# A change to a kernel

A Trainium2 kernel in Tile. Each change is traced through the code before it is run; then its result is given, and at the end why.

## The inputs

From the reference program:

~~~python
D_MODEL = 1024
BATCH = 1
SEQ = 256
DEPTH = 1
DEC_BATCH = 1
DEC_SEQ = 1024
PAST_LEN = 128
N_META = 16
GRID_W = 64
HEAD_DIM = 64
ATTN_WIDTH = D_MODEL // 2
N_Q_HEADS = ATTN_WIDTH // HEAD_DIM
N_KV_HEADS = N_Q_HEADS // 4
Q_PER_KV = N_Q_HEADS // N_KV_HEADS
KV_WIDTH = N_KV_HEADS * HEAD_DIM
FOURIER_WIDTH = D_MODEL // 2
N_FOURIER_GROUPS = 4
FOURIER_GROUP = FOURIER_WIDTH // N_FOURIER_GROUPS
D_FF = -(-(8 * D_MODEL) // (3 * 256)) * 256
IN_WIDTH = ATTN_WIDTH + 2 * KV_WIDTH + FOURIER_WIDTH + 2 * D_MODEL
ROPE_AXIS_DIM = HEAD_DIM // 2
ROPE_THETA = 10000.0
Q_BLOCK = 128
EPS = 1e-6
kernel_name = "hybrid_fnet_gqa_axial_rope_encoder"
_drawn_inputs = setup_inputs
def setup_inputs(seed: int = 0) -> dict:
    key = jax.random.key(seed)
    ks = jax.random.split(key, 14)
    def w(k, shape, fan_in, extra=1.0):
        return jax.random.normal(k, shape, jnp.float32) * (fan_in ** -0.5) * extra
    def gain(k, shape):
        return 1.0 + 0.02 * jax.random.normal(k, shape, jnp.float32)
    return {
        "x_prompt": jax.random.normal(ks[0], (BATCH, SEQ, D_MODEL), jnp.float32),
        "x_sample": jax.random.normal(ks[1], (DEC_BATCH, DEC_SEQ, D_MODEL), jnp.float32),
        "meta_tokens": jax.random.normal(ks[2], (N_META, D_MODEL), jnp.float32),
        "norm_mix_g": gain(ks[3], (DEPTH, D_MODEL)),
        "w_in": w(ks[4], (DEPTH, D_MODEL, IN_WIDTH), D_MODEL),
        "q_norm_g": gain(ks[5], (DEPTH, HEAD_DIM)),
        "k_norm_g": gain(ks[6], (DEPTH, HEAD_DIM)),
        "w_attn_o": w(ks[7], (DEPTH, ATTN_WIDTH, D_MODEL), ATTN_WIDTH),
        "w_four_o": w(ks[8], (DEPTH, FOURIER_WIDTH, D_MODEL), FOURIER_WIDTH),
        "w_out": w(ks[9], (DEPTH, D_MODEL, D_MODEL), D_MODEL),
        "norm_ffn_g": gain(ks[10], (DEPTH, D_MODEL)),
        "w_ffn_in": w(ks[11], (DEPTH, D_MODEL, 2 * D_FF), D_MODEL),
        "w_ffn_out": w(ks[12], (DEPTH, D_FF, D_MODEL), D_FF),
        "final_norm_g": gain(ks[13], (D_MODEL,)),
    }
def setup_inputs(seed=0):
    import zlib
    import numpy as np
    out = dict(_drawn_inputs(seed))
    spreads = {}
    factors = {'norm_mix_g': 6.827,
     'q_norm_g': 8.0,
     'k_norm_g': 8.0,
     'norm_ffn_g': 4.168,
     'final_norm_g': 2.739}
    for name, (base, spread) in spreads.items():
        noise = np.random.default_rng([zlib.crc32(name.encode()), seed]).standard_normal(out[name].shape)
        drawn = base * np.exp(spread * noise) if base else spread * noise
        out[name] = __import__('jax').numpy.asarray(drawn.astype(out[name].dtype))
    for name, factor in factors.items():
        out[name] = (out[name] * factor).astype(out[name].dtype)
    return out
~~~

## The kernel

This version passes the check below. Parts that the changes do not touch are left out, as marked.

~~~python
from collections import deque
import numpy as np
import concourse.bacc as bacc
import concourse.bass as bass
import concourse.tile as tile
from concourse import mybir
F32 = mybir.dt.float32
F32R = mybir.dt.float32r
AF = mybir.ActivationFunctionType
ALU = mybir.AluOpType
AX = mybir.AxisListType
PSUM = bass.MemoryType.PSUM
# ... lines 13 to 16 left out
N_META = 16
# ... lines 18 to 20 left out
NKV = 2
# ... lines 22 to 25 left out
SEQ_P = 256
LS = SEQ_S + N_META
LP = SEQ_P + N_META
SCALE = HD ** -0.5
CH_N = (512, 512, 256)
# ... lines 31 to 41 left out
QSTART = 22
KVSTART = 60
# ... lines 44 to 55 left out
class Slots:
# ... lines 57 to 64 left out
    def get(self, name, dtype=F32, where=""):
        best = []
        if self.free:
            best.append((self.free[0][0] + (1 << 30) * (where == "t"), 2, None))
        if where != "s":
            for i, (dt, _, parts) in self.open.items():
                if dt == dtype and parts:
                    best.append((parts[0][0], 0, i))
            if self.free3:
                best.append((self.free3[0][0] + (1 << 29), 1, None))
        _, kind, i = min(best, key=lambda b: b[:2])
        if kind == 2:
            i = self.free.popleft()[1]
            return Slot(("s", i), self.tile(f"slot{i}", 1, dtype, name))
        if kind == 1:
            when, i = self.free3.popleft()
            self.open[i] = dtype, self.tile(f"three{i}", 3, dtype, name), deque((when, j) for j in range(3))
        _, t, parts = self.open[i]
        j = parts.popleft()[1]
        return Slot(("p", i, j), t[:, j * SLOT : (j + 1) * SLOT])
# ... lines 85 to 87 left out
    def put(self, *slots):
        for s in slots:
            self.clock += 1
            kind, i = s.i[:2]
            if kind == "s":
                self.free.append((self.clock, i))
            elif kind == "t":
                self.free3.append((self.clock, i))
            else:
                parts = self.open[i][2]
                parts.append((self.clock, s.i[2]))
                if len(parts) == 3:
                    del self.open[i]
                    self.free3.append((self.clock, i))
# ... lines 102 to 108 left out
def f32(ap):
    return ap.bitcast(F32)
def run_all(gen):
    for _ in gen:
        pass
def weave(main, side, share):
    debt, live = 0.0, True
    for cost in main:
        debt += cost * share
        while live and debt > 0:
            try:
                debt -= next(side)
            except StopIteration:
                live = False
    return live
class Filler:
    def __init__(self, gen):
        self.gen, self.debt, self.live = gen, 0.0, True
    def __call__(self, cost):
# ... lines 128 to 134 stand in the diff
        if self.live:
            run_all(self.gen)
def chain(*gens):
    for g in gens:
        yield from g
class Kernel:
    def __init__(self, tc, nc, a, o, pools):
        self.tc, self.nc, self.a, self.o = tc, nc, a, o
        self.const, self.small, self.dram, big = pools
        self.later = None
        self.sl = Slots(big, N_SLOTS, N_TRIPLES)
# ... lines 146 to 151 left out
        self.gates = [
            [self.dram.tile([P, n], F32, name=f"gate{u}_{i}") for i, n in enumerate(CH_N)]
# ... lines 154 to 158 left out
        self.a_d = [[self.dram.tile([512, n], F32, name=f"a_d{i}{x}") for x in range(2)] for i, n in enumerate(CH_N)]
        self.f_d = self.dram.tile([516, NL], F32, name="f_d")
        self.fo_d = [self.dram.tile([P, 1280], F32, name=f"fo_d{i}") for i in range(8)]
    def split(self, src, n, name, lo_engine=None, where=""):
        nc = self.nc
        hi, lo = self.sl.get(name + "h", F32R, where), self.sl.get(name + "l", F32R, where)
        nc.scalar.copy(hi[:, :n], src[:, :n])
        (lo_engine or nc.gpsimd).tensor_tensor(lo[:, :n], src[:, :n], f32(hi[:, :n]), op=ALU.subtract)
        return hi, lo
    def load_split(self, srcs, n, name, lo_engine=None, where=""):
        raw = self.sl.get(name, F32, where)
        self.nc.sync.dma_start(raw[:, :n], srcs)
        hi, lo = self.split(raw, n, name, lo_engine, where)
        self.sl.put(raw)
        return hi, lo
    def three(self, out, pairs, first=True, last=True):
        mm = self.nc.tensor.matmul
        n = len(pairs)
        for i, ((sh, slo), (mh, ml)) in enumerate(pairs):
            mm(out, sh, mh, start=first and i == 0, stop=False)
            mm(out, sh, ml, start=False, stop=False)
            mm(out, slo, mh, start=False, stop=last and i == n - 1)
    def rstd(self, ss, n, scale, eps, name):
# ... lines 182 to 184 left out
        nc.gpsimd.tensor_scalar(r[:p, 0, :n], ss, scale, eps, op0=ALU.mult, op1=ALU.add)
        nc.gpsimd.tensor_tensor(r[:p, 1, :n], r[:p, 0, :n], self.mhalf[:p, :n], op=ALU.pow)
        return r[:, 1, :]
    def norm(self, x, out, g, rows=P, name=""):
# ... lines 189 to 192 left out
        if g is None:
            nc.vector.tensor_scalar(out[:rows, :D], x[:rows, :D], r[:rows, 0:1], None, op0=ALU.mult)
            return
        nc.vector.scalar_tensor_tensor(
            out[:rows, :D], x[:rows, :D], r[:rows, 0:1], g[:rows, :D], op0=ALU.mult, op1=ALU.mult
# ... lines 198 to 212 left out
    def free_hT(self, t):
        self.sl.put(*t["hi"], *t["lo"])
# ... lines 215 to 219 left out
    def transpose_pair(self, hs, t, off, ps, name, tag="tr"):
# ... lines 221 to 231 left out
    def gained(self, t, ks, lo, hi, pt):
        n = hi - lo
        for part in range(2):
            for j, k in enumerate(ks):
# ... lines 236 to 239 left out
                else:
                    self.nc.vector.scalar_tensor_tensor(l, src, g, f32(h), op0=ALU.mult, op1=ALU.subtract)
    def stage_a(self, ps):
        nc, a, sl = self.nc, self.a, self.sl
        order = [(0, 0), (0, 256), (2, 0), (1, 0), (1, 256)]
        loaded = {}
        def load(i):
            if i >= len(order):
                return
            c, off = order[i]
            src = a["x_prompt"] if c == 2 else a["x_sample"]
            base = off if c == 2 else c * 512 + off
            xs = []
            for j in range(2):
                x = sl.get("x")
                nc.sync.dma_start(x[:, :D], src[base + j * P : base + (j + 1) * P, :])
                xs.append(x)
            loaded[i] = xs
        wf = []
        def load_w():
            if len(wf) < 4:
                wf.append(self.load_split(a["w_f"][len(wf)], D, "wf", nc.vector))
        E = mybir.EngineType
        self.hT = [None, None, None]
        self.fT = [sl.get(f"fT{g}") for g in range(4)]
        self.fTp = [sl.get(f"fTp{g}") for g in range(2)]
        def tiles(i):
            c, off = order[i]
            if self.hT[c] is None:
                self.hT[c] = self.new_hT(c, "hT", 272)
            hs = []
            for x in loaded.pop(i):
# ... lines 272 to 274 left out
                hs.append(h)
            run_all(self.transpose_pair(hs, self.hT[c], off, ps, f"x{i}"))
            sl.put(*hs)
        def meta():
            self.norm(xm, hm, None, N_META, "m")
            pt = ps.tile([P, 512], F32, tag="tr", name="mtr")
            for k in range(KD):
                nc.tensor.transpose(
                    pt[:, k * N_META : (k + 1) * N_META], hm[:N_META, k * P : (k + 1) * P], self.ident[:N_META, :N_META]
                )
            self.gained(self.hT[2], range(KD), 256, 272, pt)
            sl.put(xm, hm)
        def fgemm(c, lo, hi):
            n = hi - lo
            for g in range(4):
                wh, wl = wf[g]
                pf = ps.tile([P, 512], F32, tag="mm", name=f"f{c}_{g}")
                self.three(
                    pf[:, :n],
                    [
                        ((wh[:, k * P : (k + 1) * P], wl[:, k * P : (k + 1) * P]), self.hpair(self.hT[c], k, lo, hi))
# ... lines 296 to 298 left out
                if c < 2:
                    b = N_META + 512 * c + lo
                    nc.scalar.copy(self.fT[g][:, b : b + n], pf[:, :n])
                else:
                    b = (g % 2) * 272
                    fp = self.fTp[g // 2]
                    nc.scalar.copy(fp[:, b + N_META : b + 272], pf[:, :256])
                    nc.vector.tensor_copy(fp[:, b : b + N_META], pf[:, 256:272])
                    nc.vector.tensor_copy(self.fT[g][:, :N_META], pf[:, 256:272])
        load(0)
# ... lines 309 to 314 left out
        with self.tc.manual_schedule(engines={E.PE, E.Activation, E.DVE, E.Pool}):
            x0, x1 = loaded.pop(0)
# ... lines 317 to 319 left out
            nc.vector.scalar_tensor_tensor(
                h1[:, :D], x1[:, :D], 1.0, x1[:, :D], op0=ALU.mult, op1=ALU.mult, accum_out=ss[:, 1:2]
            )
            pg = ps.tile([P, 512], F32, tag="mm", name="gain")
            nc.tensor.transpose(pg[:, :KD], rows[:KD, :P], self.ident[:KD, :KD])
            nc.vector.tensor_copy(self.gcol[:], pg[:, :KD])
            for x, h, i in ((x0, h0, 0), (x1, h1, 1)):
                r = self.rstd(ss[:, i : i + 1], 1, 1.0 / D, EPS, f"x0{i}")
                nc.vector.tensor_scalar(h[:, :D], x[:, :D], r[:, 0:1], None, op0=ALU.mult)
            wf.append(self.split(raw, D, "wf"))
            sl.put(raw, x0, x1, rows)
            self.hT[0] = self.new_hT(0, "hT")
            run_all(self.transpose_pair([h0, h1], self.hT[0], 0, ps, "x0"))
            sl.put(h0, h1)
        load_w()
        load(1)
# ... lines 336 to 338 left out
        load(2)
        xm, hm = sl.get("xm"), sl.get("hm")
        nc.sync.dma_start(xm[:N_META, :D], a["meta_tokens"])
        fgemm(0, 0, 256)
        tiles(2)
        meta()
        load(3)
        fgemm(0, 256, 512)
        tiles(3)
        load(4)
        fgemm(2, 0, 272)
        tiles(4)
        fgemm(1, 0, 512)
# ... lines 352 to 360 stand in the diff
                raws[i] = sl.get("wg")
                nc.sync.dma_start(raws[i][:, :D], a["w_g"][order[i]])
        def need(i, half):
            if i >= len(order):
                return
            if half == 0:
                units[i] = sl.get("wgh", F32R), sl.get("wgl", F32R)
            hi, lo = units[i]
            s = slice(half * 512, (half + 1) * 512)
            nc.scalar.copy(hi[:, s], raws[i][:, s])
            lo_engine.tensor_tensor(lo[:, s], raws[i][:, s], f32(hi[:, s]), op=ALU.subtract)
            if half:
# ... lines 373 to 379 stand in the diff
                work()
            else:
                self.later.append(work)
        load(0)
        need(0, 0)
        need(0, 1)
        load(1)
# ... lines 387 to 394 stand in the diff
                for k in range(KD):
                    s = slice(k * P, (k + 1) * P)
                    self.three(
                        pg[:, :n], [((wh[:, s], wl[:, s]), self.hpair(self.hT[c], k, 0, n))], k == 0, k == KD - 1
                    )
                    if c == chunks[0] and k == 1:
                        do(lambda i=i: need(i + 1, 0))
                    if c == chunks[0] and k == 4:
                        do(lambda i=i: (need(i + 1, 1), load(i + 2)))
                    if k == KD - 1:
                        do(lambda u=u, c=c, n=n, pg=pg: out(u, c, n, pg))
                    yield 3 * n / 2.4
            sl.put(wh, wl)
    def fourier(self, ps):
        nc, a, sl = self.nc, self.a, self.sl
        E = [sl.get(f"fe{j}") for j in range(2)]
        O = [sl.get(f"fo{j}") for j in range(2)]
        Ep, Op = sl.get("fep"), sl.get("fop")
        def fold(src, b, L, e, eb, o, ob, eng):
            h = L // 2
            eng.tensor_tensor(
                e[:, eb + 1 : eb + h], src[:, b + 1 : b + h], src[:, b + L - 1 : b + h : -1], op=ALU.add
            )
            eng.tensor_tensor(
                o[:, ob + 1 : ob + h], src[:, b + 1 : b + h], src[:, b + L - 1 : b + h : -1], op=ALU.subtract
# ... lines 420 to 423 left out
        for g in range(4):
            b = (g % 2) * 521
            fold(self.fT[g], 0, LS, E[g // 2], b, O[g // 2], b, nc.vector)
            fold(self.fTp[g // 2], (g % 2) * 272, LP, Ep, g * 137, Op, g * 137, nc.vector)
# ... lines 428 to 431 left out
        def chan(seq):
# ... lines 433 to 436 left out
            for j in range(nt):
# ... lines 438 to 452 left out
                for base, w, src in ((0, 64, ev[:, :, :64]), (256, 1, ev[:, :, 64:65])):
                    hv = u.v(4, w, b + base)[:m]
                    lv = u.v(4, w, b + 260 + base)[:m]
                    nc.scalar.copy(hv, src)
                    nc.vector.tensor_tensor(lv, src, f32(hv), op=ALU.subtract)
                b = (j % 2) * 512
                u = uo[j // 2]
                nc.scalar.copy(u[:m, b : b + 256], po[:m, :256])
                nc.vector.tensor_tensor(u[:m, b + 256 : b + 512], po[:m, :256], f32(u[:m, b : b + 256]), op=ALU.subtract)
# ... lines 462 to 479 left out
        def u_of(kind, p, uu, j, m):
            if kind == "e":
                return u_e(uu, j, m, p, 0), u_e(uu, j, m, p, 1)
            if kind == "o":
                return u_o(uu, j, m, p, 0), u_o(uu, j, m, p, 1)
            return u_4(uu, j, m, 0), u_4(uu, j, m, 1)
        def store(kind, p, st, lo, n):
            row = {"e": p * P, "o": 256 + p * P, "4": 512}[kind]
            m = 4 if kind == "4" else P
            nc.sync.dma_start(self.f_d[row : row + m, lo : lo + n], st[:m, :n])
        ms = [P, 9]
        for kind, p in kinds:
            rows = 4 if kind == "4" else P
            pf = ps.tile([P, 512], F32, tag="mm", name=f"fp{kind}{p}")
            tb = 2 * NLP if kind == "o" else 0
            self.three(
                pf[:rows, :NLP],
                [
                    (u_of(kind, p, up, j, m), (tp[j][:m, tb : tb + NLP], tp[j][:m, tb + NLP : tb + 2 * NLP]))
# ... lines 499 to 501 left out
            st = self.small.tile([P, 512], F32, tag="stage", name=f"fps{kind}{p}")
            nc.vector.tensor_copy(st[:rows, :NLP], pf[:rows, :NLP])
            store(kind, p, st, NLS, NLP)
# ... lines 505 to 513 left out
        for i, (kind, p) in enumerate(kinds):
            if i == 1:
                tab("s")
            rows = 4 if kind == "4" else P
            tt = tabs["s" if kind == "o" else "c"]
            st = sl.get("fst")
            for half in range(2):
                pf = ps.tile([P, 512], F32, tag="mm", name=f"fs{kind}{p}{half}")
                b = half * 260
                self.three(
                    pf[:rows, :260],
                    [
                        (u_of(kind, p, us, j, m), (tt[j][:m, b : b + 260], tt[j][:m, 520 + b : 520 + b + 260]))
# ... lines 527 to 529 left out
                (nc.scalar.copy if half else nc.vector.tensor_copy)(st[:rows, b : b + 260], pf[:rows, :260])
# ... lines 531 to 548 left out
        nc, sl = self.nc, self.sl
# ... lines 550 to 581 left out
    def kv_pass(self, ps):
        nc, a, sl = self.nc, self.a, self.sl
# ... lines 584 to 636 left out
    def q_pass(self, ps):
        nc, a, sl = self.nc, self.a, self.sl
# ... lines 639 to 642 left out
        for c, off, rows, t in self.TILES[:10]:
# ... lines 644 to 652 left out
            nc.vector.tensor_tensor(q4[:, :, 1, :], qr.v(NQH, HD), f32(q4[:, :, 0, :]), op=ALU.subtract)
            sl.put(qr)
            def post(t=t, qs=qs):
                qT = sl.get("qT")
                for half in range(2):
                    pt = ps.tile([P, 512], F32, tag="tr", name=f"qtr{t}{half}")
                    for i in range(4):
                        b = (half * 4 + i) * P
                        nc.tensor.transpose(pt[:, i * P : (i + 1) * P], f32(qs[:, b : b + P]), self.ident[:])
                    (nc.scalar.copy if half else nc.vector.tensor_copy)(qT[:, half * 512 : (half + 1) * 512], pt[:])
# ... lines 663 to 672 left out
    def attention(self, ps, tiles, tag_s, tag_v):
        nc, sl = self.nc, self.sl
        units = [(t, g) for t in tiles for g in range(NKV)]
# ... lines 676 to 682 left out
        class Second:
            def __init__(me, t, g, ps4, slots):
# ... lines 685 to 687 left out
                me.keys.append((self.V[10], N_META, n * P))
# ... lines 689 to 691 left out
            def turn(me):
# ... lines 693 to 697 left out
                nc.scalar.copy(pT[:rows, :512], pt[:rows, :])
                nc.vector.tensor_tensor(pT[:rows, 512:1024], pt[:rows, :], f32(pT[:rows, :512]), op=ALU.subtract)
                if len(late) == 2:
                    product()
                late.append((me, me.j, pT))
# ... lines 703 to 706 left out
        def product():
# ... lines 708 to 719 left out
            nc.scalar.copy(aos[:, :512], me.pv[:])
# ... lines 721 to 729 left out
        def turns(k):
            for me, ready in list(queue):
# ... lines 732 to 738 left out
        for i, (t, g) in enumerate(units):
            if g == 0:
                load_q(tiles.index(t) + 1)
            if t < 8:
                seq, L, cuts = "s", LS, (0, 264, 776, LS)
            else:
                seq, L, cuts = "p", LP, (0, LP)
            per = SLOT // L
            ps4, slots = [], []
            for h in range(4):
                hq = q[t][:, (4 * g + h) * P : (4 * g + h + 1) * P]
                if S is None or t < 8:
                    S = ps.tile([P, 1536], F32, tag=tag_s, name=f"S{t}{g}{h}")
                base = 248 if t < 8 else (4 * i + h) % 3 * 512
                for lo, hi in zip(cuts, cuts[1:]):
# ... lines 754 to 759 left out
                nc.vector.tensor_reduce(nb, S[:, base : base + L], axis=AX.X, op=ALU.max, negate=True)
# ... lines 761 to 763 left out
                if h % per == 0:
                    slots.append(sl.get("p"))
                p = slots[-1][:, (h % per) * L : (h % per + 1) * L]
                self.last_exp = nc.scalar.activation(p, S[:, base : base + L], AF.Exp, bias=nb, accum_out=total)
                yield "end" if i + 1 == len(units) else seq, 0, False
                def scale(p=p, rc=rc, total=total):
                    nc.vector.reciprocal(rc, total)
                    nc.vector.tensor_scalar(p, p, rc, None, op0=ALU.mult)
                ps4.append(p)
                turns(1)
                yield "end" if i + 1 == len(units) else seq, 0 if queue else 1000, True
                n += 1
            if g == NKV - 1:
                sl.put(q.pop(t))
                if t == tiles[-1]:
                    sl.put(*self.kv_slots[:6])
            queue.append((Second(t, g, ps4, slots), n + 1))
        scale()
        while queue:
            for half in range(2):
                turns(half)
                yield "drain", 0, True
            n += 1
        while late:
            product()
# ... lines 789 to 795 stand in the diff
            else:
                self.later.append(work)
        def load(i):
            if i < 8:
# ... lines 800 to 805 stand in the diff
            w = raws.pop(i)
            vec = nc.vector.tensor_tensor
            vec(w[:, :256], w[:, :256], w[:, 512:768], op=ALU.add)
            vec(w[:, 256:512], w[:, 768:1024], w[:, 256:512], op=ALU.subtract)
            u = units[i] = sl.get("wmf2", F32R)
            nc.scalar.copy(u[:, :512], w[:, :512])
            vec(u[:, 512:1024], w[:, :512], f32(u[:, :512]), op=ALU.subtract)
            sl.put(w)
        raw = [sl.get("fr") for _ in range(4)]
        for k, r in enumerate(raw):
            nc.sync.dma_start(r[:, :NL], self.f_d[k * P : (k + 1) * P, :])
        tails = [(sl.get("x64r"), sl.get("x64", F32R), self.f_d[512:516, :], NL, 32)]
        tails.append((sl.get("y64r"), sl.get("y64", F32R), a["w_64"], D, 64))
# ... lines 819 to 822 left out
        load(0)
        yield 0
        fh, fl = [], []
        def part(r):
            h, l = sl.get("fh", F32R), sl.get("fl", F32R)
            nc.scalar.copy(h[:, :NL], r[:, :NL])
            nc.gpsimd.tensor_tensor(l[:, :NL], r[:, :NL], f32(h[:, :NL]), op=ALU.subtract)
            sl.put(r)
            fh.append(h)
            fl.append(l)
        def tail(r, t, n, lo):
            for b in (0, 32, 64):
                nc.scalar.copy(t[b : b + 4, :n], r[b : b + 4, :n])
            x = slice(lo, lo + 4)
# ... lines 837 to 842 stand in the diff
        x64, y64 = tails[0][1], tails[1][1]
        for r in raw:
            do(lambda r=r: part(r))
        yield 1500
        for i in range(8):
            for half in range(2):
                c = slice(half * HL, (half + 1) * HL)
                pp = []
                for odd in range(2):
                    pm = self.mm[0].tile([P, 512], F32, tag=self.mm[1], name=f"fo{i}{half}{odd}")
                    if odd == 0:
                        nc.tensor.matmul(
                            pm[:, :HL], y64[:68, i * P : (i + 1) * P], x64[:68, c], start=True, stop=False
                        )
                    for k in range(2 * odd, 2 * odd + 2):
                        u = units[i]
                        w = u[:, k * P : (k + 1) * P], u[:, 512 + k * P : 512 + (k + 1) * P]
                        self.three(
                            pm[:, :HL], [(w, (fh[k][:, c], fl[k][:, c]))], odd == 1 and k == 2, k % 2 == 1
                        )
# ... lines 863 to 869 stand in the diff
                    nc.scalar.copy(st[:, 512 : 512 + HL], pp[1][:, :HL])
                    spans = [(1, HL, LS, 0, 0)]
                    if half:
                        spans = [(1 + HL, NLS - HL, LS, 0, 0), (1, NLP, LP, NLS - HL, SEQ_S)]
# ... lines 874 to 890 stand in the diff
        nc, sl = self.nc, self.sl
        n = CH_N[c]
        per = 1024 // n
        out = self.af[c] = []
        pieces = [(self.a_d[c], j) for j in range(4 // per)]
        loaded = {}
        def load(i):
            if i == len(pieces):
                return
            srcs, j = pieces[i]
            loaded[i] = [sl.get("af") for _ in srcs]
            for src, raw in zip(srcs, loaded[i]):
                nc.sync.dma_start(
                    raw.v(per, n), src[:][j * per * P : (j + 1) * per * P, :].rearrange("(k p) n -> p k n", p=P)
                )
        load(0)
        yield 1
        for i in range(len(pieces)):
            load(i + 1)
            raws = loaded.pop(i)
            if len(raws) == 2:
                r, x = (r[:, :1024] for r in raws)
                nc.vector.tensor_tensor(r, r, x, op=ALU.add)
            out.append(self.split(raws[0], 1024, "af", nc.vector, "t"))
            sl.put(*raws)
            yield 1
# ... lines 917 to 983 stand in the diff
                if i % per == 0:
                    where = "s" if c else "t"
                    mh.append(sl.get(f"mh{c}", F32R, where))
                    ml.append(sl.get(f"ml{c}", F32R, where))
                pm = self.mm[0].tile([P, 512], F32, tag=self.mm[1], name=f"m{c}{i}")
                for k in range(4):
                    w = hl[:, k * P : (k + 1) * P], hl[:, 512 + k * P : 512 + (k + 1) * P]
                    mv = tuple(af[c][k // per][x][:, (k % per) * n : (k % per + 1) * n] for x in range(2))
# ... lines 992 to 1003 stand in the diff
    def w_out(self, tiles, ps, then=None, apart=False):
        nc, a, sl = self.nc, self.a, self.sl
        units = {}
        def need(i):
            if i < 8 and i not in units:
                engine = nc.vector if i in DVELO else nc.gpsimd
                units[i] = self.load_split(a["w_out"][i], 1024, "wo", engine, "s")
        def left(t, k):
            c = t // 4
            n = CH_N[c]
# ... lines 1014 to 1023 left out
        def add(t, half, acc):
            X = self.X[t][:, half * 512 : (half + 1) * 512]
            nc.vector.tensor_tensor(X, X, acc[:], op=ALU.add)
            if half:
                nc.sync.dma_start(self.x_d[t][:], self.X[t][:, :D])
        need(0)
        yield 0
        for half in range(2):
            acc = [
                ps[0].tile([P, 512], F32, tag="out" if i < 4 else "in", name=f"wo{t}{half}")
                for i, t in enumerate(tiles)
            ]
            if half and apart:
                need(7)
                next(then)
                for ti, t in enumerate(tiles):
                    for kk in range(4):
                        product(acc[ti], t, kk, units[4 + kk])
                        yield 1300
                    add(t, half, acc[ti])
                for kk in range(4):
                    sl.put(*units.pop(4 + kk))
                continue
            for kk in range(4):
                i = half * 4 + kk
                need(i + 1)
                if apart and kk >= 2:
                    need(i + 3)
# ... lines 1052 to 1057 left out
                if i == 7:
                    next(then)
                w = units.pop(i)
# ... lines 1061 to 1064 left out
            for ti, t in enumerate(tiles):
                add(t, half, acc[ti])
# ... lines 1067 to 1079 left out
    def h2_norm(self, tiles, gf):
        for t in tiles:
            if t not in self.h2:
                h = self.h2[t] = self.sl.get("h2", F32, "s")
                self.norm(self.X[t], h, gf, P, f"n2{t}")
                self.sl.put(self.X.pop(t))
    def second_norm(self, u, v, chunk, off, gf, ps):
        nc, sl = self.nc, self.sl
        self.h2_norm((u, v), gf)
        hs = [self.h2.pop(t) for t in (u, v)]
        yield LAG
        def turn(i, half):
            pt = ps.tile([P, 512], F32, tag="in", name=f"h2{u}{i}{half}")
            for k in range(4):
                kk = 4 * half + k
                nc.tensor.transpose(pt[:, k * P : (k + 1) * P], hs[i][:, kk * P : (kk + 1) * P], self.ident[:])
            return pt[:]
        def put(op, src):
            if (chunk, op) not in self.left:
                self.left_op(chunk, op)
            h, l, n, bh, bl = self.left[chunk, op]
            hv, lv = (x.v(4, n, b)[:, :, off : off + P] for x, b in ((h, bh), (l, bl)))
            sv = src.rearrange("p (k c) -> p k c", k=4)
            nc.scalar.copy(hv, sv)
            nc.vector.tensor_tensor(lv, sv, f32(hv), op=ALU.subtract)
# ... lines 1105 to 1112 left out
        nc.scalar.copy(a21, p21)
        s1 = add(hs[1][:, :512], a21, p22, ALU.subtract)
        put(1, s1)
        yield 2000
        s2 = add(hs[0][:, :512], s1, p11, ALU.subtract)
        put(3, s2)
        yield 1000
        put(4, add(a21, p11, a21, ALU.subtract))
# ... lines 1121 to 1127 left out
    def ffn_units(self):
        nc, a, sl = self.nc, self.a, self.sl
        raws = {}
        def load(e, x):
            if e < len(STEPS):
                raw = raws[e, x] = sl.get("wi", F32, "s")
                nc.sync.dma_start(raw[:, :1024], a["w_fi"][2 * STEPS[e][0] + x])
        def add(out, x, y):
            nc.vector.tensor_tensor(out, x, y, op=ALU.add)
        load(0, 0)
        load(0, 1)
# ... lines 1139 to 1163 left out
    def ffn_in(self, ps, units, side, then):
        nc, sl = self.nc, self.sl
        s0, s1, s2 = (sl.get(f"sc{i}", F32, "s") for i in range(3))
        scratch = [(s1[:, 0:384], s1[:, 384:768], s0[:, 0:768], s2[:, 0:768])]
        ahead = deque()
        def need(n):
            while len(ahead) < n:
                w = next(units, None)
                if w is None:
                    return
                ahead.append(w)
        vec = nc.vector.tensor_tensor
        p5, gate = {}, {}
        for e, (f, chunks) in enumerate(STEPS):
# ... lines 1178 to 1239 left out
    def ffn_out(self, ps):
        nc, a, sl = self.nc, self.a, self.sl
# ... lines 1242 to 1244 left out
        order = [(j, k) for j in range(7) for k in ks]
        raws, left, right, w, loaded, late = {}, {}, {}, {}, set(), deque()
        def load(i):
            if i >= len(order) or i in loaded:
                return
            loaded.add(i)
            j, k = order[i]
            raws[i] = sl.get("act")
            nc.sync.dma_start(raws[i][:, :640], self.act_d[j][k][:])
            if j < 2:
                w[k, j] = sl.get("wfo")
                nc.sync.dma_start(w[k, j][:, :D], a["w_fo"][k + j * NH])
        def add(out, x, y):
            vec(out, x, y, op=ALU.add)
        def need(i):
            if i >= len(order) or i in left:
                return
            j, k = order[i]
            b11, b12 = w[k, 0][:, :512], w[k, 0][:, 512:1024]
            if j > 1:
                b21, b22 = w[k, 1][:, :512], w[k, 1][:, 512:1024]
            if j == 1:
                add(b11, b11, b12)
            if j == 3:
                add(b11, b11, b22)
            if j == 4:
                add(b12, b12, b22)
            src = (b11, b11, b21 if j > 1 else None, b11, b12, b22 if j > 1 else None, b21 if j > 1 else None)[j]
            raw = raws.pop(i)
            left[i] = [sl.get("act2", F32R) for _ in range(2)]
            for x, (lo, n) in zip(left[i], ((0, 384), (384, 256))):
                nc.scalar.copy(x[:, :n], raw[:, lo : lo + n])
                vec(x[:, n : 2 * n], raw[:, lo : lo + n], f32(x[:, :n]), op=ALU.subtract)
            sl.put(raw)
            r = right[i] = sl.get("wfo2", F32R)
            nc.scalar.copy(r[:, :512], src)
            vec(r[:, 512:1024], src, f32(r[:, :512]), op=ALU.subtract)
            if j == 4:
                add(b21, b21, b11)
                sl.put(w[k, 0])
            if j == 6:
                sl.put(w[k, 1])
# ... lines 1287 to 1294 left out
        def product(acc, i, t, lo=0, hi=512):
            r = right[i]
            self.three(
                acc[:, : hi - lo],
                [(cols(i, t), (r[:, lo:hi], r[:, 512 + lo : 512 + hi]))],
                order[i][1] == ks[0],
                order[i][1] == ks[-1],
            )
        X = {}
        def load_x(half):
            for t in halves[half]:
# ... lines 1306 to 1311 left out
        for i in range(3):
            load(i)
        for i in range(2):
            need(i)
        yield
        u2, t5 = parts(), parts()
        for j in range(7):
            acc = {}
            for kk in range(NH):
                i = j * NH + kk
                lead = LEAD[j]
                for x in range(lead + 2):
                    load(i + x)
                for x in range(lead + 1):
                    need(i + x)
# ... lines 1327 to 1336 left out
                if j < 6:
                    sl.put(*left.pop(i), right.pop(i))
# ... lines 1339 to 1356 left out
    def ffn_sum(self, j, t, acc, X, halves, u2, t5, gl, late):
        vec = self.nc.vector.tensor_tensor
        x1, x2 = (X.get(h[t]) for h in halves)
        if j == 0:
            self.nc.scalar.copy(u2[t], acc[:])
        elif j == 1:
            self.nc.scalar.copy(t5[t], acc[:])
# ... lines 1364 to 1367 left out
        elif j == 3:
            vec(u2[t], u2[t], acc[:], op=ALU.add)
            vec(t5[t], t5[t], u2[t], op=ALU.subtract)
        elif j == 4:
            v = x2[:, 512:1024]
            vec(v, v, acc[:], op=ALU.subtract)
            vec(v, v, t5[t], op=ALU.add)
            vec(u2[t], u2[t], acc[:], op=ALU.add)
        elif j == 5:
# ... lines 1377 to 1379 left out
            late.append((halves[0][t], x1))
# ... lines 1381 to 1388 left out
    def finish_part(self, t, X, y, p, gl):
# ... lines 1390 to 1395 left out
        def gain(lo, hi):
            nc.vector.tensor_tensor(X[:, lo:hi], X[:, lo:hi], gl[:, lo:hi], op=ALU.mult)
        if i:
            gain(*THIRDS[i - 1])
        if i == 2:
# ... lines 1401 to 1403 left out
            nc.vector.tensor_scalar(y[:, :512], X[:, :512], r[:, 0:1], None, op0=ALU.mult)
# ... lines 1405 to 1408 left out
        y = self.sl.get("y")
        self.norm(X, y, gl, P, f"fin{t}")
        self.store(t, y, 0, D, self.nc.sync)
        self.sl.put(y, X)
    def psum(self, name, tags):
        return PsumPools(self.tc, name, tags)
    def build(self):
        sl = self.sl
        with self.psum("pa", {"tr": 3, "mm": 4}) as ps:
# ... lines 1418 to 1437 stand in the diff
        units = self.ffn_units()
        w1 = self.w_out((4, 6, 5, 7), ps_e, units, True)
        w02 = self.w_out((0, 2, 1, 3, 8, 9), ps_e, w1)
        m12 = self.merge([1, 2], w02)
        m0 = self.merge([0], m12)
        with self.psum("pd", {"S": (1, 1536), "tr": 2, "pv": 1, "g": 2}) as ps:
            E = mybir.EngineType
            self.mm = ps, "g"
            with self.tc.manual_schedule(engines={E.PE, E.Activation, E.DVE}):
                later = self.later = deque()
                for kind, more, slack in self.attention(ps, [8, 9] + list(range(8)), "S", "pv"):
                    while slack and later:
                        later.popleft()()
                    gates(self.FILL[kind] + more)
                while later:
                    later.popleft()()
                self.later = None
            af = self.load_af(0)
            next(af)
            gates(1300)
            next(m0)
# ... lines 1459 to 1466 stand in the diff
            run_all(m0)
            run_all(m12)
            gf = self.load_gain("norm_ffn_g")
            run_all(w02)
            self.left, self.h2 = {}, {}
            pairs = [self.second_norm(u, v, i >= 3, i % 3 * P, gf, ps) for i, (u, v) in enumerate(PAIRS)]
            early = chain(*pairs[:3])
            with self.tc.manual_schedule(engines={E.PE}):
                weave(w1, early, 1.0)
                run_all(early)
# ... lines 1477 to 1479 left out
            self.ffn_in(ps, units, chain(*pairs[3:]), out)
            run_all(out)
# ... lines 1482 to 1499 left out
def tables():
# ... lines 1501 to 1505 left out
    def pos(L, nt, ls):
        n = np.arange(nt * P)[:, None]
        ang = 2 * np.pi * ((n * ls[None]) % L) / L
        keep = (n <= L // 2) * (L ** -0.5)
        return np.cos(ang) * keep, np.sin(ang) * keep
    for s, x in zip("cs", pos(LS, 5, np.arange(1, 521))):
        t["pos_" + s] = np.concatenate(parts(x), axis=1).reshape(5, P, 1040)
    cp, sp = pos(LP, 2, np.arange(1, NLP + 1))
# ... lines 1514 to 1522 left out
    t["rope_m"] = rope(np.full(N_META, -1), np.arange(N_META))
    return {k: np.ascontiguousarray(v, dtype=np.float32) for k, v in t.items()}
def layout(x_prompt, x_sample, meta_tokens, norm_mix_g, w_in, q_norm_g, k_norm_g, w_attn_o, w_four_o, w_out,
# ... lines 1526 to 1528 left out
    def units(m):
# ... lines 1530 to 1546 left out
    ug, uu = units(wfi[:, :D_FF]), units(wfi[:, D_FF:])
    d = {
# ... lines 1549 to 1555 left out
        "w_f": units(w[:, 768:1280]),
        "w_g": units(w[:, 1280:]),
        "w_q": rows(w[:, :512], 2),
        "w_kv": rows(w[:, 512:768], 4),
        "w_ma": units(A(w_attn_o)[0]),
        "w_mf": units(fa),
        "w_64": w4[:, 64],
        "w_mb": units(fb),
# ... lines 1564 to 1568 left out
def kernel(**inputs):
# ... lines 1570 to 1573 left out
    a = {k: nc.dram_tensor(k, v.shape, F32, kind="ExternalInput").ap() for k, v in arrays.items()}
    o = {
        "y_prompt": nc.dram_tensor("y_prompt", (SEQ_P, D), F32, kind="ExternalOutput").ap(),
        "y_sample": nc.dram_tensor("y_sample", (SEQ_S, D), F32, kind="ExternalOutput").ap(),
    }
    with tile.TileContext(nc) as tc:
        with (
            tc.tile_pool(name="const", bufs=1) as const,
            tc.tile_pool(name="small", bufs=2) as small,
            tc.tile_pool(name="dram", bufs=1, space=DRAM) as dram,
            tc.tile_pool(name="big", bufs=1) as big,
# ... lines 1585 to 1589 left out
~~~

## The check

Each version is built for the chip and then run in the instruction-level simulator with its race detector on. The run must end, and the outputs must be finite and agree with the reference within bounds. A version can fail by a data race, a semaphore race, a deadlock, NaN or inf, wrong values, a read of memory that it has not written, or a refusal by the build. The simulator fills memory that was never written with NaN and refuses most reads of bytes that still belong to an earlier tile. Tile gives a tile its slot at its first write; tiles of one tag take their slots in the order in which the code first writes them, while other ready work may be reordered; a deadlock over slots is found when the kernel is built.

## Change 1, to the kernel above

~~~diff
--- before.py
+++ after.py
@@ -128,7 +128,10 @@
         self.debt += cost
         while self.live and self.debt > 0:
             try:
-                self.debt -= next(self.gen)
+                cost = next(self.gen)
+                if cost is None:
+                    return
+                self.debt -= cost
             except StopIteration:
                 self.live = False
     def rest(self):
@@ -352,9 +355,8 @@
         for h, l in wf:
             sl.put(h, l)
     FILL = {"s": 640, "p": 400, "end": 640, "drain": 900}
-    def gate_gen(self, chunks, lo_engine, then=None):
+    def gate_gen(self, order, chunks, lo_engine):
         nc, a, sl = self.nc, self.a, self.sl
-        order = list(range(16))
         raws, units = {}, {}
         def load(i):
             if i < len(order):
@@ -373,7 +375,10 @@
                 sl.put(raws.pop(i))
         def out(u, c, n, pg):
             st = self.small.tile([P, 512], F32, tag="stage", name=f"gs{u}_{c}")
-            nc.scalar.copy(st[:, :n], pg[:, :n])
+            if u < 8:
+                nc.scalar.copy(st[:, :n], pg[:, :n])
+            else:
+                nc.scalar.activation(st[:, :n], pg[:, :n], AF.Sigmoid)
             nc.scalar.dma_start(self.gates[u][c][:], st[:, :n])
         def do(work):
             if self.later is None:
@@ -387,8 +392,6 @@
         yield 0
         for i, u in enumerate(order):
             wh, wl = units.pop(i)
-            if then and i == 14:
-                next(then)
             for c in chunks:
                 n = CH_N[c]
                 pg = self.mm[0].tile([P, 512], F32, tag=self.mm[1], name=f"g{u}_{c}")
@@ -789,7 +792,9 @@
         sl.put(*self.kv_slots[6:])
     def fourier_out(self):
         nc, a, sl = self.nc, self.a, self.sl
-        raws, units = {}, {}
+        self.free_hT(self.hT[1])
+        self.free_hT(self.hT[2])
+        raws, units, gates = {}, {}, {}
         def do(work):
             if self.later is None:
                 work()
@@ -800,6 +805,12 @@
                 raws[i] = sl.get("wmf")
                 nc.sync.dma_start(raws[i][:, :512], a["w_mf"][i])
                 nc.sync.dma_start(raws[i][:, 512:1024], a["w_mb"][i])
+        def load_gates(i):
+            if i < 8:
+                gates[i] = sl.get("fg"), sl.get("fgp")
+                for c in range(3):
+                    b, n = 512 * (c % 2), CH_N[c]
+                    nc.sync.dma_start(gates[i][c // 2][:, b : b + n], self.gates[8 + i][c][:])
         def need(i):
             if i >= 8:
                 return
@@ -837,6 +848,7 @@
             nc.gpsimd.tensor_tensor(t[x, :n], r[x, :n], f32(t[x, :n]), op=ALU.subtract)
             sl.put(r)
         load(1)
+        load_gates(0)
         do(lambda: need(0))
         for r, t, _, n, lo in tails:
             do(lambda r=r, t=t, n=n, lo=lo: tail(r, t, n, lo))
@@ -863,7 +875,7 @@
                         yield 3 * HL / 2.2
                     pp.append(pm)
                 if half == 0:
-                    do(lambda i=i: (need(i + 1), load(i + 2)))
+                    do(lambda i=i: (need(i + 1), load(i + 2), load_gates(i + 1)))
                 def out(i=i, half=half, pp=pp):
                     st, sd = sl.get("fst"), sl.get("fsd")
                     nc.scalar.copy(st[:, :HL], pp[0][:, :HL])
@@ -874,17 +886,25 @@
                     for l, n, L, b, t0 in spans:
                         skip = max(0, N_META - l)
                         x, y = st[:, b : b + n], st[:, 512 + b : 512 + b + n]
-                        nc.gpsimd.tensor_tensor(sd[:, b + skip : b + n], x[:, skip:], y[:, skip:], op=ALU.add)
-                        t = t0 + l + skip - N_META
-                        nc.sync.dma_start(self.fo_d[i][:, t : t + n - skip], sd[:, b + skip : b + n])
+                        d = sd[:, b + skip : b + n]
+                        nc.gpsimd.tensor_tensor(d, x[:, skip:], y[:, skip:], op=ALU.add)
+                        g = gates[i][L == LP]
+                        t = l + skip - N_META
+                        nc.gpsimd.tensor_tensor(d, d, g[:, t : t + n - skip], op=ALU.mult)
+                        t += t0
+                        nc.sync.dma_start(self.fo_d[i][:, t : t + n - skip], d)
                         n -= l + n - 1 == L // 2
                         d = sd[:, 512 + b : 512 + b + n]
                         nc.gpsimd.tensor_tensor(d, x[:, n - 1 :: -1], y[:, n - 1 :: -1], op=ALU.subtract)
-                        t = t0 + L - (l + n - 1) - N_META
+                        t = L - (l + n - 1) - N_META
+                        nc.gpsimd.tensor_tensor(d, d, g[:, t : t + n], op=ALU.mult)
+                        t += t0
                         nc.sync.dma_start(self.fo_d[i][:, t : t + n], d)
                     sl.put(st, sd)
+                    if half:
+                        sl.put(*gates.pop(i))
                 do(out)
-                yield 0
+                yield None
             do(lambda i=i: sl.put(units.pop(i)))
         do(lambda: sl.put(*fh, *fl, x64, y64))
     def load_af(self, c):
@@ -917,67 +937,57 @@
     def merge(self, chunks, then):
         nc, a, sl = self.nc, self.a, self.sl
         raws, units = {}, {}
+        first = 0 in chunks
         def load(i):
             if i == 8:
                 return
-            wa = sl.get("wm")
-            nc.sync.dma_start(wa[:, :512], a["w_ma"][i])
+            wa = None
+            if first:
+                wa = sl.get("wm")
+                nc.sync.dma_start(wa[:, :512], a["w_ma"][i])
             gts = []
             for c in chunks:
                 n = CH_N[c]
-                gt, fo = sl.get("gt"), sl.get("fo")
+                gt = sl.get("gt")
                 nc.sync.dma_start(gt[:, :n], self.gates[i][c][:])
-                nc.sync.dma_start(gt[:, n : 2 * n], self.gates[8 + i][c][:])
-                gts.append((gt, fo))
+                nc.sync.dma_start(gt[:, n : 2 * n], self.fo_d[i][:, 512 * c : 512 * c + n])
+                gts.append(gt)
             raws[i] = wa, gts
-        def load_fo(i):
-            if i == 8:
-                return
-            for c, (gt, fo) in zip(chunks, units[i][1] if i in units else raws[i][1]):
-                n = CH_N[c]
-                nc.sync.dma_start(fo[:, :n], self.fo_d[i][:, 512 * c : 512 * c + n])
-        def gate_fo(i):
-            if i == 8:
-                return
-            for c, (gt, fo) in zip(chunks, units[i][1]):
-                n = CH_N[c]
-                nc.gpsimd.tensor_tensor(fo[:, :n], fo[:, :n], gt[:, n : 2 * n], op=ALU.mult)
         def need(i):
             if i == 8:
                 return
-            wa, gts = raws.pop(i)
-            hl = sl.get("wm2", F32R, "t")
-            nc.scalar.copy(hl[:, :512], wa[:, :512])
-            nc.vector.tensor_tensor(hl[:, 512:1024], wa[:, :512], f32(hl[:, :512]), op=ALU.subtract)
-            for c, (gt, fo) in zip(chunks, gts):
+            wa, units[i] = raws.pop(i)
+            if first:
+                hl = sl.get("wm2", F32R, "t")
+                nc.scalar.copy(hl[:, :512], wa[:, :512])
+                nc.vector.tensor_tensor(hl[:, 512:1024], wa[:, :512], f32(hl[:, :512]), op=ALU.subtract)
+                sl.put(wa)
+                self.wm.append(hl)
+            for c, gt in zip(chunks, units[i]):
                 n = CH_N[c]
                 with self.tc.issue_after(self.last_exp.ins):
-                    nc.scalar.activation(gt[:, : 2 * n], gt[:, : 2 * n], AF.Sigmoid)
-            sl.put(wa)
-            units[i] = hl, gts
+                    nc.scalar.activation(gt[:, :n], gt[:, :n], AF.Sigmoid)
+        if first:
+            self.wm = []
         load(0)
         need(0)
         af = self.af
-        if 0 not in chunks:
+        if not first:
             for c in chunks:
-                run_all(self.load_af(c))
+                if c not in af:
+                    run_all(self.load_af(c))
         for c in chunks:
             self.M[c] = [], []
         load(1)
         yield 0
-        load_fo(0)
-        load_fo(1)
-        gate_fo(0)
         for i in range(8):
             need(i + 1)
-            gate_fo(i + 1)
             if i < 6:
                 load(i + 2)
-                load_fo(i + 2)
-            hl, gts = units.pop(i)
+            hl, gts = self.wm[i], units.pop(i)
             if i == 7:
                 next(then)
-            for c, (gt, fo) in zip(chunks, gts):
+            for c, gt in zip(chunks, gts):
                 n = CH_N[c]
                 mh, ml = self.M[c]
                 per = 1024 // n
@@ -992,12 +1002,13 @@
                     self.three(pm[:, :n], [(w, mv)], k == 0, k == 3)
                     yield 3 * n / 2.4
                 nc.vector.tensor_tensor(gt[:, :n], pm[:, :n], gt[:, :n], op=ALU.mult)
-                nc.vector.tensor_tensor(gt[:, :n], gt[:, :n], fo[:, :n], op=ALU.add)
+                nc.vector.tensor_tensor(gt[:, :n], gt[:, :n], gt[:, n : 2 * n], op=ALU.add)
                 b = (i % per) * n
                 nc.scalar.copy(mh[-1][:, b : b + n], gt[:, :n])
                 nc.vector.tensor_tensor(ml[-1][:, b : b + n], gt[:, :n], f32(mh[-1][:, b : b + n]), op=ALU.subtract)
-                sl.put(gt, fo)
-            sl.put(hl)
+                sl.put(gt)
+            if not first:
+                sl.put(hl)
         for c in chunks:
             for h, l in af[c]:
                 sl.put(h, l)
@@ -1418,20 +1429,20 @@
             self.stage_a(ps)
         with self.psum("pb", {"mm": 4, "tr": 2, "g": 2}) as ps:
             self.mm = ps, "g"
-            gates = self.gate_gen([0], self.nc.vector)
+            four = self.gate_gen(range(8, 16), [0, 1, 2], self.nc.vector)
+            gates = chain(self.gate_gen(range(8), [0], self.nc.vector), four)
             q_pass, kv_pass = self.q_pass(ps), self.kv_pass(ps)
             def ahead(main, start, then):
                 for i, cost in enumerate(main):
                     if i == start:
                         next(then)
                     yield cost
-            weave(ahead(self.fourier(ps), QSTART, q_pass), gates, 0.6)
-            weave(ahead(q_pass, KVSTART, kv_pass), gates, 0.62)
-            weave(kv_pass, gates, 0.6)
+            weave(ahead(self.fourier(ps), QSTART, q_pass), gates, 1.1)
+            weave(ahead(q_pass, KVSTART, kv_pass), gates, 1.1)
+            weave(kv_pass, gates, 1.1)
             run_all(gates)
             self.free_hT(self.hT[0])
-            fo = self.fourier_out()
-            gates = Filler(chain(self.gate_gen([1, 2], self.nc.gpsimd, fo), fo))
+            gates = Filler(chain(self.gate_gen(range(8), [1, 2], self.nc.gpsimd), self.fourier_out()))
             next(gates.gen)
         self.M, self.X, self.af = {}, {}, {}
         ps_e = []
@@ -1459,8 +1470,6 @@
             for _ in af:
                 gates(1300)
             gates.rest()
-            self.free_hT(self.hT[1])
-            self.free_hT(self.hT[2])
         with self.psum("pe", {"in": 4, "out": 4}) as ps:
             self.mm = ps, "in"
             ps_e.append(ps)
~~~

### Trace

1. The diff, in order.
 - `Filler.__call__`: a `None` yield ends the call and leaves the debt.
 - `gate_gen`: takes `order`; `out` applies Sigmoid for u >= 8 (tag `stage`, DRAM `self.gates`); the `then` hook goes.
 - `fourier_out`: frees `hT[1]` and `hT[2]` first; adds `load_gates` (slots `fg`, `fgp`), two Pool multiplies per span, and `yield None` after each half.
 - `merge`: reads gated `fo_d` into `gt[:, n:2n]`; keeps `hl` in `self.wm`; drops `load_fo` and `gate_fo`.
 - `build`: chunks 1 and 2 of units 8..15 move to phase `pb`, shares become 1.1, and the late frees are removed.

2. Are all gates still produced? In `pb`, `range(8)` covers chunk 0 and `range(8, 16)` covers chunks 0, 1 and 2. The Filler covers `range(8)` with chunks 1 and 2. All 16 x 3 tiles have a writer. Units 8..15 are complete at `run_all(gates)`, before `load_gates` is emitted. Closed.

3. Is Sigmoid applied exactly once? Units 8..15 are stored after `AF.Sigmoid`, and Pool multiplies by them unchanged. Units 0..7 are stored raw, and merge activates only `gt[:, :n]`. ScalarE may read PSUM and write SBUF, so the operand is legal. The Pool operands are SBUF slots, never PSUM. Closed.

4. Gate indices. NL is 520 + 136 = 656 and two halves of HL cover it, so HL = 328.
 - Half 0: l=1, skip=15, t=0, length 313; mirror t = 1040-328-16 = 696, up to 1024.
 - Half 1, sample: l=329, n=192, t=313 to 505; n becomes 191, mirror t=505 to 696.
 - Prompt: t=0 to 121, then n=135, t=121 to 256.
 
 `gates[i][L == LP]` picks `fgp` for the prompt. Chunks land at 0, 512 and 0 of the second slot. Every output is written once and inside its tile. Closed.

5. Are the frees of `hT` early? The chain enters `fourier_out` only after the last `three` of `gate_gen` has been emitted. Deferred `out` reads `pg`, not `hT`. The q and kv passes finish in `pb`. The old frees are gone, so there is no double put.

6. Does merge read `fo_d` too early? `next(m0)` precedes `gates.rest()` and now loads `fo_d[0]` and `fo_d[1]`; the old `load_fo` came after the yield. Budget: 80 heads with two Filler calls each. Sixteen prompt heads give 16 x 800 = 12,800, and 64 sample heads give 64 x 1280 = 81,920, about 94,700 in all. The gate work is 8 units x 8 x (640 + 320) = 61,440, then 1500. About 31,700 remains, and a half costs 4 x 3 x 328 / 2.2 = 1789. Four halves cover units 0 and 1, so they are emitted during attention. Closed by that arithmetic.

7. The same arithmetic shows that `fourier_out` now runs inside attention. Previously the gates alone cost 16 x 7680 = 122,880, above 94,700, so its halves were reached after `self.later = None`. Its `do(out)` is now deferred while PE, Activation and DVE are under `manual_schedule`.

8. Are `units[i + 1]` and `gates[i]` ready? `need(i + 1)` and `load_gates(i + 1)` are queued at half 0. Half 1 ends with another `None`, and of any two successive calls in the head loop one has a drain before it. Index 0 is loaded directly, and `yield 1500` exceeds a 640 debt. Closed.

9. Is the PSUM tag `g` drained in time? Pool `pd` gives `g` two buffers. One half takes both, `pm` for odd 0 and odd 1. The next half's first matmul therefore needs the slot that deferred `out` reads through `nc.scalar.copy(st[:, :HL], pp[0][:, :HL])`.

10. When is `out` emitted? `while slack and later` drains only on True yields. Each head yields False after `self.last_exp`, then True after `turns(1)`. Let the `None` fall in a True call. The next yield is False, nothing is drained, and the Filler adds 640 to a positive debt, so the next half's matmul is emitted first. Then come `turns(1)`, the True yield, and only then `out`.

11. Does a `None` fall in a True call? A half needs 1789 / 640 = 2.8 calls, so the spacing is mostly 3, with some 2. A spacing of 3 flips the parity. Over 16 halves both parities occur.

12. Does the late `out` merely delay, or close a cycle? PE in program order holds the next half's matmul, blocked until the `g` slot is released by the ACT copy in `out`. Behind it on PE are the transposes emitted by `turns(1)`. On ACT, `nc.scalar.copy(pT[:rows, :512], pt[:rows, :])` from `Second.turn` precedes `out` and waits for those transposes. The Trainium skill states ScalarE's queue is strict FIFO and that matmuls run in program order. The loop is matmul, `out`, `pT` copy, transpose, matmul.

13. The body of `turns` is left out, so whether `turns(1)` always emits a `turn` is not printed. A sample unit needs turns over nine key blocks within four heads, and the drain loop calls both `turns(0)` and `turns(1)`, so the printed call is expected to do so.

14. Remaining places. `self.wm[i]` is filled by m0's `need` before m12 starts at i == 7 and is put back only by m12. The extra held slots cannot be totalled, because the slot counts are left out. `af` is filled for chunks 1 and 2 as before.

15. Weighing: the arithmetic, the gating and the `fo_d` order close. The open fault is the two-buffer `g` tag with a deferred evacuation across a call without slack. It is structural rather than timing-dependent, if `turns(1)` emits transposes. The forecast is a cycle over the PSUM slots, found at build, with some doubt left by the unseen body.

Verdict before the run: it deadlocks (chance of passing: 42 in 100).

### Result

The version deadlocked.

~~~text
DeadlockException: Deadlock detected!
Tile wm2_1114_7358 (needed by I-7359, InstTensorCopy from kernel.py::962) is waiting for a slot of tag 'three5' of pool 'big' (bufs=1); all of that tag's slots are held by fg_773_5597.
Tile fg_834_5958 (needed by I-5960, InstDMACopy from kernel.py::813) is waiting for a slot of tag 'slot1' of pool 'big' (bufs=1); all of that tag's slots are held by wmf2_770_5591.
Tile fg_806_5782 (needed by I-5784, InstDMACopy from kernel.py::813) is waiting for a slot of tag 'slot18' of pool 'big' (bufs=1); all of that tag's slots are held by wmf_772_5594.
Tile fo100_5693 (needed by I-5694, InstMatmult from kernel.py::866) is waiting for a slot of tag 'g' of pool 'pd' (bufs=2); all of that tag's slots are held by fo010_5610, fo011_5618.
Tile fgp_863_6120 (needed by I-6123, InstDMACopy from kernel.py::813) is waiting for a slot of tag 'slot5' of pool 'big' (bufs=1); all of that tag's slots are held by p_790_5691.
Tile af_1110_7349 (needed by I-7351, InstDMACopy from kernel.py::923) is waiting for a slot of tag 'slot13' of pool 'big' (bufs=1); all of that tag's slots are held by kT_368_2814.
Tile af_1169_7582 (needed by I-7584, InstDMACopy from kernel.py::923) is waiting for a slot of tag 'slot15' of pool 'big' (bufs=1); all of that tag's slots are held by af_1111_7350.
If the tiles on a line above must be live at the same time, raise bufs= for their tag or give some of them another tag.
  line 1588, in kernel: with tile.TileContext(nc) as tc:
~~~

## Trying a fix

Steps 9, 10 and 12 found it. The fourth `Tile` line of the message has `fo100` at its first matmul wait for tag `g` of pool `pd` (bufs=2), held by `fo010` and `fo011`. Their `out` is still in `later`, because `yield None` ends only one Filler call. The generator must stay parked until `later` is drained.

~~~diff
--- before.py
+++ after.py
@@ -906,4 +906,6 @@
                 do(out)
                 yield None
+                while self.later:
+                    yield None
             do(lambda i=i: sl.put(units.pop(i)))
         do(lambda: sl.put(*fh, *fl, x64, y64))
~~~

A call after a False yield now meets `None` again; only a call after a drain resumes, so both `g` tiles have their copies emitted before the next half takes them. The debt is kept, and four halves still fit in the roughly 31,700 left by step 6. With `self.later` None the loop ends at once. The other waits should dissolve with the cycle, but emission shifts, so a slot shortage or a second slot cycle may remain. Chance of passing: 77 in 100.

The patched version passed the check.

The run confirms that parking at `None` until `later` is empty breaks the cycle and that no slot shortage follows; the patched version was not run on a chip. The patch cures the fault. It gives up starting the next half in a call without slack. The handover from the last deferred gate `out` to the first half has no such guard: it rests on `yield 1500` exceeding the debt, so it could be mended too.

## Why change 1 failed

The rule comes from the code and the message: under `manual_schedule`, an instruction on a listed engine that waits for a PSUM slot holds back everything written after it in the region on that engine, so the copy that frees the slot must not be queued, on a listed engine, behind work that needs those held instructions. Emitting that copy before the slot is needed again is enough to ensure this. Before the change, two things protected these lines. The halves came after `self.later = None`, so `do(out)` emitted its copies at once. What did run inside attention, `gate_gen`, takes only one slot of the tag per group.

On a chip. The build stops while the instructions are being ordered, so no program exists and nothing reaches a chip.

The trace in hindsight. The forecast was right. Steps 9, 10 and 12 decided it.

Step 8 holds for what it asks: `need(i + 1)` and `load_gates(i + 1)` are queued two halves before their use, so a drain comes between. It does not cover `out`, which must come before the very next half.

Step 6's "Closed by that arithmetic" leaves out that each `None` ends a call. Its "about 94,700 in all" is also too low: it omits the 1000 that each True yield adds while `queue` is empty, such as the first unit's four, and the calls of the drain loop at 900 each. Both only add room. Its total still leaves ample room: about 31,700 over 1789 is some 17 halves by cost, and about 49 calls of 640 are left for the four halves needed. The patched version adds parked calls and passed.

Steps 12 and 13 rested on the left-out bodies of `turns` and `Second.turn`; the results settle the deadlock and its cure, but not that exact ring.

To carry over. When a generator that fills a fixed number of PSUM slots is moved under a manual schedule with its evacuation deferred to a queue, check every call able to start the next allocation, including the calls that do not drain. Where that allocation needs a slot still to be evacuated, either the queued evacuation has been emitted by then, or nothing ahead of it on its own engine waits for work placed behind that allocation.
